# A change to a kernel

A Trainium2 kernel in raw Bass. Each change is traced through the code before it is run; then its result is given, and at the end why.

## The inputs

From the reference program:

~~~python
D_MODEL = 1024
BATCH = 1
SEQ = 1024
DEPTH = 1
N_META = 16
GRID_W = 64
BRANCH_W = D_MODEL // 2
D_MIX = 3 * BRANCH_W
NORM_EPS = 1e-6
NA_HD = 64
NA_HEADS = BRANCH_W // NA_HD
WIN_R = 8
WIN_C = 16
GLA_HEADS = 4
GLA_DV = BRANCH_W // GLA_HEADS
GLA_DK = GLA_DV // 2
GLA_KW = GLA_HEADS * GLA_DK
GLA_LR = 16
GLA_NORMALIZER = 16.0
GLA_CHUNK = 64
GLA_NORM_EPS = 1e-5
RW_N = 64
RW_HEADS = BRANCH_W // RW_N
RW_W_LORA = 64
RW_A_LORA = 64
RW_V_LORA = 32
RW_GN_EPS = 64e-5
CONV_W = 3
NA_COLS = 4 * BRANCH_W
GLA_COLS = 2 * GLA_KW + 2 * BRANCH_W + 2 * GLA_LR
RW_SHIFT_COLS = 3 * BRANCH_W + 2 * RW_W_LORA + 2 * RW_A_LORA
RW_COLS = RW_SHIFT_COLS + BRANCH_W
P_IN = NA_COLS + GLA_COLS + RW_COLS
_first_inputs = first_inputs
_narrow_inputs = first_inputs
DEPTH_2 = 2
N_MIXERS = 2
HEAD_DIM = 64
N_Q_HEADS = D_MODEL // HEAD_DIM
N_KV_HEADS = N_Q_HEADS // 4
GQA_GROUP = N_Q_HEADS // N_KV_HEADS
WINDOW = 128
BLOCK = 128
ROT_DIM = HEAD_DIM // 4
ROPE_THETA = 500000.0
def setup_inputs(seed=0):
    out = dict(first_inputs(seed))
    for name, value in second_inputs(seed + 1).items():
        if name != "x":
            out[name + "_2"] = value
    return out
def setup_inputs(seed=0):
    import zlib
    import numpy as np
    out = dict(_drawn_inputs(seed))
    spreads = {}
    factors = {'attn_sink_2': 64.0, 'lru_b_rgate_2': 55.421, 'lru_b_igate_2': 33.595}
    for name, (base, spread) in spreads.items():
        noise = np.random.default_rng([zlib.crc32(name.encode()), seed]).standard_normal(out[name].shape)
        drawn = base * np.exp(spread * noise) if base else spread * noise
        out[name] = __import__('jax').numpy.asarray(drawn.astype(out[name].dtype))
    for name, factor in factors.items():
        out[name] = (out[name] * factor).astype(out[name].dtype)
    return out
~~~

## The kernel

This version passes the check below. Parts that the changes do not touch are left out, as marked.

~~~python
from contextlib import ExitStack, contextmanager
import numpy as np
import concourse.bass as bass
from concourse import mybir
F32 = mybir.dt.float32
I32 = mybir.dt.int32
U32 = mybir.dt.uint32
ALU = mybir.AluOpType
ACT = mybir.ActivationFunctionType
AX = mybir.AxisListType
P = 128
D = 1024
KD = D // P
SEQ = 1024
# ... lines 15 to 18 left out
COLS = X0 + SEQ
NT = SEQ // P
NC = SEQ // CH
# ... lines 22 to 27 left out
HALF = (slice(0, 64), slice(64, 128))
# ... lines 29 to 32 left out
RB = 4
# ... lines 34 to 42 left out
        self.sem, self.n = sem, 0
    def up(self, by=1):
        self.n += by
        return self.sem, by
    def now(self):
        return self.sem, self.n
# ... lines 49 to 86 left out
    gp, done = k.nc.gpsimd, k.constants_done
# ... lines 88 to 95 left out
        gp.affine_select(out=ap, in_=ap, compare_op=ALU.is_ge, fill=0.0, base=base, pattern=[[col, cols]],
                         channel_multiplier=part).then_inc(*done.up())
# ... lines 98 to 113 left out
def block_one_norm(k, c, ps, io, hnT, sb):
    nc = k.nc
    with stage(k, sb) as st:
# ... lines 117 to 126 left out
        col = [slice(X0 + t * P, X0 + (t + 1) * P) for t in range(NT)] + [slice(M0, X0)]
# ... lines 128 to 191 left out
    for j, (col, n) in enumerate(spans):
# ... lines 193 to 206 left out
def attention_branch(k, c, ps, io, hnT, mix, sb):
    nc = k.nc
    with stage(k, sb) as st:
        NP, RING, TILES = BW // P, 4, 16
# ... lines 211 to 226 left out
        gate = st.sb("na_gate", [P, NP, SEQ])
# ... lines 228 to 283 left out
        def setup_gpsimd(gp):
# ... lines 285 to 294 left out
            near, far = slice(0, 8), slice(8, 16)
# ... lines 296 to 401 left out
        def fill_tensor(pe, t, part):
# ... lines 403 to 410 left out
            elif lo < 48:
# ... lines 412 to 417 left out
        def scores_tensor(pe, t):
# ... lines 419 to 422 left out
            for i in (2 * t, 2 * t + 1):
                p, rb, w = item(i)
                queries = slice(CH * (i % TILES), CH * (i % TILES) + CH)
# ... lines 426 to 475 left out
        def span_scalar(ac, kind, p, j):
# ... lines 477 to 485 left out
            elif kind == K:
# ... lines 487 to 516 left out
        def gate_scalar(ac, p):
            for j in range(2):
                s = at[G, p][1] + j
                ac.wait_ge(projected.sem, s + 1)
                ac.activation(gate[:, p, 512 * j:512 * j + 512], bank_of(s)[:, :], ACT.Sigmoid).then_inc(*sig.up())
# ... lines 522 to 558 left out
        def gate_vector(ve, p):
            for j in range(2):
                s = slice(512 * j, 512 * j + 512)
                ve.wait_ge(sig.sem, 2 * p + j + 1)
                ve.tensor_tensor(gate[:, p, s], bank_of(at[G, p][1] + j)[:, :], gate[:, p, s], ALU.mult).then_inc(*gated.up())
        def out_vector(ve, i):
# ... lines 565 to 568 left out
            out, gt = (t[:, 4 * CH * rb:4 * CH * (rb + 1)].rearrange("p (y x c) -> p y x c", y=4, x=4)[:, :, w, :]
                       for t in (oT[p % 2], gate[:, p, :]))
# ... lines 571 to 575 left out
        def vector(ve):
# ... lines 577 to 612 left out
            for j in range(2):
                s = slice(512 * j, 512 * j + 512)
                ve.wait_ge(*gated.now())
                ve.tensor_tensor(oT[(NP - 1) % 2][:, s], oT[(NP - 1) % 2][:, s], gate[:, NP - 1, s], ALU.mult).then_inc(*finished.up())
# ... lines 617 to 630 left out
def chunk_sums(ve, out, x, keep, d):
    if d == 0:
        return [ve.tensor_tensor_scan(out[:, :], keep[:, 0, :], x[:, :], 0.0, ALU.mult, ALU.add)]
    back = slice(COLS - 1, X0 - 1, -1)
# ... lines 635 to 641 left out
def by_chunk(ap):
    return ap.rearrange("p (c t) -> p c t", t=CH)
def gla_branch(k, c, ps, io, hnT, mix, sb):
    nc = k.nc
    with stage(k, sb) as st:
        PAIRS, GROUPS = 2, NC // RB
# ... lines 648 to 650 left out
        gd, up = st.sb("gla_gd", [48, COLS]), st.sb("gla_up", [48, 2 * P])
# ... lines 652 to 654 left out
        lw, cum, tmp, qe, ke = ([st.sb(f"gla_{n}{d}", [P, COLS]) for d in range(2)]
                                for n in ("log_decay", "sums", "tmp", "qe", "ke"))
        dec = [[st.sb(f"gla_dec{x}{d}", [P, NC + 1]) for d in range(2)] for x in range(2)]
        kT, A = [st.sb(f"gla_kt{x}", [P, 2, RB, CH]) for x in range(2)], st.sb("gla_at", [P, 2, NC, CH])
        S = [st.sb(f"gla_state{d}", [P, NC + 2, P]) for d in range(2)]
        mask = st.sb("gla_mask", [P, 2, CH])
        gate, o = st.sb("gla_gate", [P, 2, SEQ]), st.sb("gla_out", [P, 2, SEQ])
# ... lines 662 to 665 left out
        grown, ended = st.sem("grown"), st.sem("ended")
# ... lines 667 to 670 left out
        mix_out = [st.sem(f"mix_out{p}") for p in range(PAIRS)]
# ... lines 672 to 678 left out
        units += [("gate", p, j, h) for p in range(2) for h in range(2) for j in range(2)]
# ... lines 680 to 697 left out
        def tokens(ch):
            return slice(CH * ch, CH * ch + CH)
# ... lines 700 to 702 left out
        for p in range(PAIRS):
            blocks += [("k", p, base + 256 + p * P), ("q", p, base + p * P)]
        for p in range(PAIRS):
            blocks += [("gate", 2 * p + h, base + 2 * BW + p * 256 + h * P) for h in range(2)]
        block_of = {(kind, p): i for i, (kind, p, _) in enumerate(blocks)}
        def last_unit(i):
            kind, p, _ = blocks[i]
            return number[("k", p, 2, 0) if kind == "k" else ("q", p, 1, 0) if kind == "q" else ("gate", p // 2, 1, p % 2)]
# ... lines 711 to 722 left out
        def store(sp, p):
            for j in range(2):
                for h in range(2):
                    s = slice(512 * j, 512 * j + 512)
                    sp.wait_ge(normed.sem, 4 * p + 2 * j + h + 1)
                    sp.dma_start(mix[2 * p + 4 + h][:, s], o[:, h, s]).then_inc(*mix_out[p].up(16))
        def sync(sp):
# ... lines 730 to 741 left out
            for p in range(PAIRS):
                store(sp, p)
            for p in range(PAIRS):
                sp.wait_ge(mix_out[p].sem, 64)
        def gpsimd(gp):
# ... lines 747 to 754 left out
            for p in range(PAIRS):
# ... lines 756 to 785 left out
        def block_tensor(pe, kind, p, j, h=0):
            i = block_of[kind, 2 * p + h if kind == "gate" else p]
# ... lines 788 to 846 left out
        def sum_tensor(pe, p):
            for j in range(2):
                for h in range(2):
                    claim(pe, "sum", p, j, h)
                    pe.wait_ge(squared.sem, 4 * p + 2 * j + h + 1)
                    pe.matmul(bank("sum", p, j, h)[:, :], c["ones"][:, :],
                              tmp[h][:, 512 * j:512 * j + 512]).then_inc(*made.up())
        def tensor(pe):
# ... lines 855 to 879 left out
            block_tensor(pe, "gate", 0, 0, 0)
            scores_tensor(pe, 1, 0)
            block_tensor(pe, "gate", 0, 1, 0)
            outer_tensor(pe, 1, 0)
            scores_tensor(pe, 1, 1)
            block_tensor(pe, "gate", 0, 0, 1)
            outer_tensor(pe, 1, 1)
            scores_tensor(pe, 1, 2)
            block_tensor(pe, "gate", 0, 1, 1)
            outer_tensor(pe, 1, 2)
            scores_tensor(pe, 1, 3)
            block_tensor(pe, "gate", 1, 0, 0)
            outer_tensor(pe, 1, 3)
            scores_tensor(pe, 1, 4)
            block_tensor(pe, "gate", 1, 1, 0)
            outer_tensor(pe, 1, 4)
            for j in range(2):
                block_tensor(pe, "gate", 1, j, 1)
# ... lines 898 to 900 left out
        def v_scalar(ac, p, j):
            ready(ac, "v", p, j, 0)
            n = len(chunks_of(j))
            chunks, b = slice(chunks_of(j)[0], chunks_of(j)[-1] + 1), bank("v", p, j, 0)[:, 0:n * P].rearrange("p (c v) -> p c v", v=P)
# ... lines 905 to 907 left out
        def log_scalar(ac, p, d):
            ac.wait_ge(lowered.sem, 2 * p + d + 1)
            s = slice(M0, COLS)
            ac.activation(tmp[d][:, s], tmp[d][:, s], ACT.Exp).then_inc(*logged.up())
            ac.wait_ge(*logged.now())
            ac.activation(tmp[d][:, s], tmp[d][:, s], ACT.Ln, bias=1.0).then_inc(*logged.up())
        def grow_scalar(ac, p, d):
            ac.wait_ge(summed.sem, 3 * p + 1 + 2 * d)
            ends, out = by_chunk(cum[d][:, :]), dec[p][d]
# ... lines 917 to 921 left out
            ac.activation(lw[d][:, :], cum[d][:, :], ACT.Exp, scale=-1.0 / 16).then_inc(*grown.up())
            ac.wait_ge(*ended.now())
            ac.activation(cum[d][:, :], cum[d][:, :], ACT.Exp, scale=1.0 / 16).then_inc(*grown.up())
# ... lines 925 to 933 left out
        def square_scalar(ac, p, half):
            ac.wait_ge(read.sem, 2 * p + half + 1)
            for h in range(2):
                ac.activation(tmp[h][:, 512 * half:512 * half + 512], ps[3 + 2 * half + h][:, :], ACT.Square).then_inc(*squared.up())
        def root_scalar(ac, p):
            for j in range(2):
                for h in range(2):
                    s = slice(512 * j, 512 * j + 512)
                    ready(ac, "sum", p, j, h)
                    ac.activation(tmp[h][:, s], bank("sum", p, j, h)[:, :], ACT.Ln, bias=eps[:, 0:1],
                                  scale=1.0 / P).then_inc(*done("sum", p, j, h))
                    ac.wait_ge(*emptied_by("sum", p, j, h))
                    ac.activation(tmp[h][:, s], tmp[h][:, s], ACT.Exp, scale=-0.5).then_inc(*rooted.up())
        def gate_scalar(ac, p, j, h):
            ready(ac, "gate", p, j, h)
            if p:
                ac.wait_ge(scaled.sem, 4)
            ac.activation(gate[:, h, 512 * j:512 * j + 512], bank("gate", p, j, h)[:, :], ACT.Sigmoid).then_inc(*sig.up())
# ... lines 952 to 1000 left out
        def lower_vector(ve, p, d):
            s = slice(M0, COLS)
            for b in range(3):
                ve.wait_ge(*emptied_by("low", p, b, d))
            ve.scalar_tensor_tensor(tmp[d][:, s], lw[d][:, s], -1.0, lw[d][:, s], ALU.mult, ALU.min).then_inc(*lowered.up())
        def sums_vector(ve, p, d):
            s = slice(M0, COLS)
            ve.wait_ge(logged.sem, 4 * p + 2 * d + 2)
            ve.scalar_tensor_tensor(lw[d][:, s], lw[d][:, s], 0.0, tmp[d][:, s], ALU.min, ALU.subtract).then_inc(*logsig.up())
# ... lines 1010 to 1013 left out
        def key_vector(ve, p, j):
            col, n = SPANS[j]
            ready(ve, "k", p, j, 0)
            for d in range(2):
                ve.wait_ge(grown.sem, 4 * p + 2 * d + 1)
                ve.tensor_tensor(ke[d][:, col:col + n], bank("k", p, j, 0)[:, 0:n], lw[d][:, col:col + n],
                                 ALU.mult).then_inc(*done("k", p, j, 0))
        def query_vector(ve, p, j):
            col, n = SEQ_SPANS[j]
            ready(ve, "q", p, j, 0)
            for d in range(2):
                ve.wait_ge(grown.sem, 4 * p + 2 * d + 2)
# ... lines 1026 to 1040 left out
        def chain_vector(ve, p):
            ve.wait_ge(*decayed.now())
            for i in range(NC - 1):
                for d, old, new in ((0, 1 + i, 2 + i), (1, NC - i, NC - 1 - i)):
                    if i:
                        ve.wait_ge(chain.sem, 30 * p + 2 * i + d - 1)
                    ve.scalar_tensor_tensor(S[d][:, new, :], S[d][:, old, :], dec[p][d][:, old:old + 1], S[d][:, new, :],
                                            ALU.mult, ALU.add).then_inc(*chain.up())
        def out_vector(ve, p, half):
            s = slice(512 * half, 512 * half + 512)
# ... lines 1051 to 1056 left out
        def gate_vector(ve, p, j, h):
            s = slice(512 * j, 512 * j + 512)
            ve.wait_ge(sig.sem, 4 * p + 2 * h + j + 1)
            ve.tensor_tensor(gate[:, h, s], bank("gate", p, j, h)[:, :], gate[:, h, s], ALU.mult).then_inc(*done("gate", p, j, h))
        def norm_vector(ve, p):
            for j in range(2):
                for h in range(2):
                    s = slice(512 * j, 512 * j + 512)
                    ve.wait_ge(rooted.sem, 4 * p + 2 * j + h + 1)
                    ve.wait_ge(*emptied_by("gate", p, j, h))
                    ve.tensor_tensor(tmp[h][:, s], tmp[h][:, s], gate[:, h, s], ALU.mult).then_inc(*scaled.up())
                    ve.wait_ge(*scaled.now())
                    ve.wait_ge(*o_copied.now())
                    ve.scalar_tensor_tensor(o[:, h, s], o[:, h, s], ng[:, 0:1], tmp[h][:, s], ALU.mult,
                                            ALU.mult).then_inc(*normed.up())
        def vector(ve):
# ... lines 1073 to 1109 left out
            norm_vector(ve, 0)
# ... lines 1111 to 1120 left out
            norm_vector(ve, 1)
# ... lines 1122 to 1129 left out
def rwkv_branch(k, c, ps, io, hnT, mix, sb):
    nc = k.nc
    with stage(k, sb) as st:
        PAIRS, GROUPS, FULL = 4, 5, 4
# ... lines 1134 to 1136 left out
        KB, AR = ([st.sb(f"rw_{n}{d}", [P, NC + 1, P]) for d in range(2)] for n in ("kb", "ar"))
        gate, bonus, y = full("gate", SEQ), full("bonus", SEQ), full("y", SEQ)
# ... lines 1139 to 1142 left out
        vec = {n: st.sb(f"rw_{n}c", [P, 4]) for n in ("k_k", "k_a", "one_k_a", "r_k", "ln_g", "ln_b")}
        dec = [[st.sb(f"rw_dec{x}{d}", [P, NC + 1]) for d in range(2)] for x in range(2)]
        S, eps = st.sb("rw_state", [P, 2, CH]), st.sb("rw_eps", [P, 1])
# ... lines 1146 to 1149 left out
        s0 = slice(M0, COLS)
        g, small_in, small_done = st.sem("rw_setup"), st.sem("rw_small_in"), st.sem("rw_small_done")
        w_in = [st.sem(f"rw_w_in{i}") for i in range(3)]
        projected, copied, mixed_in, ranked, lora, tanhed = (st.sem(n) for n in (
            "projected", "raw_copied", "convolved", "low_rank", "lora", "tanhed"))
        padded, summed, excluded, grown, first_grown, ended, alpha_k, alpha_meta = (st.sem(n) for n in (
            "padded", "summed", "excluded", "grown", "first_grown", "ended", "alpha_k", "alpha_meta"))
        squared, totalled, capped, rooted, keyed, scaled_r, built = (st.sem(n) for n in (
            "squared", "totalled", "capped", "rooted", "keyed", "scaled_r", "kb_ar_built"))
# ... lines 1159 to 1172 left out
        n_sum, n_cent, n_sq, n_var, n_root, n_chain, n_done = (st.sem(n) for n in (
            "gn_sum", "gn_centred", "gn_squared", "gn_var", "gn_root", "gn_chain", "gn_done"))
        mix_out = st.sem("mix_out")
        class Lane:
# ... lines 1177 to 1198 left out
            def cols(self, d):
                return slice(self.first[d], self.first[d] + self.n)
        K_ = lambda d: HALF[d]
        B_ = lambda d: HALF[1 - d]
        slot_k = lambda d: slice(CH * d, CH * d + CH)
        slot_b = lambda d: slice(CH - CH * d, 2 * CH - CH * d)
        sa, sr = slice(0, CH), slice(CH, 2 * CH)
# ... lines 1206 to 1210 left out
        def norm_tmp(p, i):
            return work[(p + 1) % 2][:, COLS + 512 * i:COLS + 512 * i + 512]
# ... lines 1213 to 1219 left out
        def setup_gpsimd(gp):
# ... lines 1221 to 1226 left out
            for i, h in enumerate(HALF):
                for d, sign in ((0, 1), (1, -1)):
                    select(m_sc[d][h, sa], CH, -1, sign, -sign)
                    select(m_sc[d][h, sr], CH, 0, sign, -sign)
# ... lines 1231 to 1240 left out
        def prepare_gpsimd(gp, p):
            if p:
                gp.wait_ge(*eyed.now())
            (excl0, _, excl1, _), raw_z, raw_x, (kx, kk, _), tmp = temps(p)
            edges = [raw_z[:, M0:M0 + 1], raw_z[:, COLS + 1:COLS + 2], excl0[:, 0:M0], excl1[:, 0:M0],
                     raw_x[:, M0:M0 + 1], raw_x[:, COLS + 1:COLS + 2], kx[:, 0:M0], kk[:, 0:M0]]
            if p:
                gp.wait_ge(ds_made.sem, GROUPS * p - 1)
            for t in edges[0:4 if p else 8]:
                gp.memset(t, 0.0).then_inc(*padded.up())
            for d, excl in enumerate((excl0, excl1)):
                gp.wait_ge(summed.sem, 3 * p + 1 + 2 * d)
                gp.tensor_tensor(excl, temps(p)[0][2 * d + 1], excl, ALU.subtract).then_inc(*excluded.up())
            if p:
                gp.wait_ge(ds_made.sem, GROUPS * p)
                for t in edges[4:]:
# ... lines 1257 to 1266 stand in the diff
            for d in range(2):
                gp.tensor_tensor(L.TT[B_(d)], L.SC[B_(d), d, :, :, sa],
                                 eye[B_(d), :].unsqueeze(1).unsqueeze(1).broadcast_to([CH, 2, L.n, CH]),
                                 ALU.add).then_inc(*eyed.up())
        def gpsimd(gp):
            for p in range(PAIRS):
                prepare_gpsimd(gp, p)
                for q in range(GROUPS):
                    group_gpsimd(gp, GROUPS * p + q)
        def load_small(sp):
            for name, t in (("rw_conv", conv), ("rw_w0", w0), ("rw_a0", a0)):
                sp.dma_start(t[:, :, :].rearrange("p a b -> p (a b)"), io[name + "_cols"]).then_inc(*small_in.up(16))
            for n in ("k_k", "k_a", "r_k", "ln_g", "ln_b"):
# ... lines 1280 to 1282 left out
        def sync(sp):
            cols = [RW0 + 3 * BW, RW0 + 3 * BW + P]
            ends = [3, 6]
            for p in range(PAIRS):
# ... lines 1287 to 1292 left out
                    sp.dma_start(wb[i % 3][:, :, :], w3[:, :, col:col + P]).then_inc(*w_in[i % 3].up(16))
                if i == 2:
                    load_small(sp)
                if i >= 10 and i % 4 == 2:
                    store(sp, i // 4 - 2)
            sp.wait_ge(projected.sem, ends[15])
            sp.dma_start(k.first[0][:, :, :].rearrange("p k c -> p (k c)"), io["w_out"][0][0:P, :]).then_inc(*k.first_in[0].up(16))
            sp.wait_ge(projected.sem, ends[16])
            sp.dma_start(k.first[1][:, :, :].rearrange("p k c -> p (k c)"), mix[0]).then_inc(*k.first_in[1].up(16))
            store(sp, PAIRS - 2)
            store(sp, PAIRS - 1)
            sp.wait_ge(mix_out.sem, 32 * PAIRS)
        def store(sp, p):
            for i in range(2):
                s = slice(512 * i, 512 * i + 512)
                sp.wait_ge(n_done.sem, 2 * p + i + 1)
                sp.dma_start(mix[p + 8][:, s], y[:, s]).then_inc(*mix_out.up(16))
        def block_tensor(pe, i, banks, spans, parts=None):
            if i < 2:
                pe.wait_ge(*ahead[i])
            else:
                pe.wait_ge(w_in[i % 3].sem, 16 * (i // 3 + (i % 3 == 2)))
            for j, (col, n) in spans:
                lo, hi = parts or (0, KD)
                for d in range(lo, hi):
                    m = pe.matmul(banks[j][:, 0:n], wb[i % 3][:, d, :], hnT[:, d, col:col + n], start=d == 0,
                                  stop=d == KD - 1)
                if hi == KD:
                    m.then_inc(*projected.up())
        def lora_tensor(pe, p, items):
            bank = Lane(GROUPS * p).bank
            for i in items:
                which, j, d = i // 6, i % 6 // 2, i % 2
                col, n = SPANS[j]
                if i < 3:
                    if p == 0:
                        pe.wait_ge(copied.sem, 9)
                        pe.wait_ge(tanhed.sem, 1)
                        pe.wait_ge(mixed_in.sem, 6)
# ... lines 1332 to 1345 left out
        def r_tensor(pe, p, j, lo=0, hi=KD):
            if lo == 0:
                if p == 0:
                    pe.wait_ge(copied.sem, 4 + j)
                elif j == 0:
                    pe.wait_ge(p_ready.sem, GROUPS * p)
                elif j == 1:
# ... lines 1353 to 1372 left out
        def bonus_tensor(pe, p):
            pe.wait_ge(bonus_in.sem, 2 * p + 2)
            if p:
                pe.wait_ge(n_root.sem, 4 * p)
# ... lines 1377 to 1384 left out
        def norm_var_tensor(pe, p):
            for i in range(2):
                pe.wait_ge(n_sq.sem, 2 * p + i + 1)
                pe.matmul(ps[6 + i][:, :], c["halves"][:, :], norm_tmp(p, i)).then_inc(*n_var.up())
        def scores_tensor(pe, G, d):
            L = Lane(G)
            if d == 0:
                if L.q == 0:
                    pe.wait_ge(built.sem, 6 * (L.p + 1))
                    pe.wait_ge(scaled_r.sem, 2 * (L.p + 1))
                    pe.wait_ge(mixed_in.sem, 6 + 9 * (L.p + 1))
                elif L.q == 1:
# ... lines 1397 to 1403 left out
            for i in range(L.n):
                for h in range(2):
                    x = pe.matmul(L.bank[h][:, i * P:i * P + P], KB[d][HALF[h], L.first[d] + i, :],
                                  AR[d][HALF[h], L.first[d] + i, :])
            x.then_inc(*scored.up())
        def powers_tensor(pe, G, second):
# ... lines 1410 to 1412 left out
            elif L.q >= 2:
                pe.wait_ge(q_ready.sem, 2 * (G - 1))
            for i in range(L.n):
                for h, d in (((1, 0), (0, 1)) if second else ((0, 0), (1, 1))):
                    x = pe.matmul(L.tall(2)[B_(d), h, i, :], AR[d][HALF[h], L.first[d] + i, sa],
                                  KB[d][HALF[h], L.first[d] + i, slot_b(d)])
            x.then_inc(*(p0_made if second else p0_first).up())
        def a_tensor(pe, G):
            L = Lane(G)
            pe.wait_ge(inv_masked.sem, G + 1)
            for i in range(L.n):
                for d in range(2):
                    x = pe.matmul(L.tall(2)[B_(d), :, i, :], AR[d][:, L.first[d] + i, sa], c["ident"][:, :])
# ... lines 1426 to 1448 left out
        def square_wait(pe, G, e):
# ... lines 1450 to 1456 left out
            elif e == 1:
# ... lines 1458 to 1534 left out
        def last_level_and_akv_tensor(pe, G):
            L, N = Lane(G - 1), Lane(G)
# ... lines 1537 to 1539 left out
            old, new = L.units(), N.units()
            for u in range(len(new)):
                if u < len(old):
                    x = inverse_unit(pe, L, 5, *old[u])
                    if u == len(old) - 1:
# ... lines 1545 to 1558 left out
        def first_level_and_wu_tensor(pe, G):
            L, N = Lane(G - 1), Lane(G)
            old, new = L.units(), N.units()
            square_tensor(pe, G, 1)
            pe.wait_ge(tt_added.sem, 5 * (G - 1) + 5)
            for u in range(len(new)):
# ... lines 1565 to 1567 left out
                if u < len(old):
                    x = wu_unit(pe, L, 0, *old[u])
                    if u == len(old) - 1:
                        x.then_inc(*w_made.up())
            inverse_wait(pe, G, 1)
            for u in range(len(new)):
# ... lines 1574 to 1576 left out
                if u < len(old):
                    x = wu_unit(pe, L, 1, *old[u])
                    if u == len(old) - 1:
                        x.then_inc(*u_made.up())
        def qpd_tensor(pe, G):
# ... lines 1582 to 1584 left out
            for second, (q_pairs, p_pairs) in enumerate(((across, along), (along, across))):
                if second:
                    pe.wait_ge(qp_first.sem, G + 1)
                for i in range(L.n):
                    for d, h in q_pairs:
                        q = pe.matmul(L.flat(2)[HALF[h], d, i, :], L.W[B_(d), h, i, :], L.SC[B_(d), d, h, i, sr])
# ... lines 1591 to 1611 left out
            for d in range(2):
                for i in range(L.n):
                    for h in range(2):
                        x = pe.matmul(y_bank[HALF[h], d, i, :], L.VU[:, d, h, i, :], L.SC[:, d, h, i, sr])
# ... lines 1616 to 1633 left out
        def between_tensor(pe, p):
            G, old, new = GROUPS * p - 1, p > 0, p < PAIRS
            if old:
# ... lines 1637 to 1647 left out
            if old:
# ... lines 1649 to 1652 left out
            if old:
# ... lines 1654 to 1656 left out
            if old:
                qpd_tensor(pe, G)
            elif new:
                lora_tensor(pe, p, range(12))
            for i in range(4):
# ... lines 1662 to 1664 left out
                if old:
# ... lines 1666 to 1669 left out
            if old:
# ... lines 1671 to 1673 left out
            if old:
# ... lines 1675 to 1680 left out
        def tensor(pe):
            for i in range(2):
                block_tensor(pe, i, ps[3 * i:3 * i + 3], enumerate(SPANS))
            for p in range(PAIRS):
# ... lines 1685 to 1734 left out
            between_tensor(pe, PAIRS)
# ... lines 1736 to 1739 left out
        def lora_scalar(ac, p):
            bank, (sig0, _, sig1, _) = Lane(GROUPS * p).bank, temps(p)[0]
            for i in range(12):
# ... lines 1743 to 1748 left out
                elif j == 0:
                    ac.activation(KB[d][:, 0, slot_b(d)][:, M0:], bank[i % 3][:, 0:META], ACT.Sigmoid,
                                  bias=bias).then_inc(*alpha_meta.up())
                    ac.activation(KB[d][:, 1:1 + (n - META) // CH, slot_b(d)], by_chunk(bank[i % 3][:, META:n]), ACT.Sigmoid,
                                  bias=bias).then_inc(*lora.up())
                else:
                    ac.activation(KB[d][:, col // CH:(col + n) // CH, slot_b(d)], by_chunk(bank[i % 3][:, 0:n]), ACT.Sigmoid,
                                  bias=bias).then_inc(*lora.up())
        def grow_scalar(ac, p, d):
            excl, csum = temps(p)[0][2 * d:2 * d + 2]
            ac.wait_ge(summed.sem, 3 * p + 1 + 2 * d)
            ac.activation(KB[d][:, :, slot_k(d)], by_chunk(csum), ACT.Exp, scale=DECAY).then_inc(*grown.up())
            ends, out = by_chunk(csum), dec[p % 2][d]
# ... lines 1762 to 1766 left out
        def alpha_scalar(ac, p, d):
            excl, col = temps(p)[0][2 * d], slice(p, p + 1)
            ac.wait_ge(excluded.sem, 2 * p + d + 1)
            ac.activation(AR[d][:, :, sa], by_chunk(excl), ACT.Exp, scale=-DECAY).then_inc(*first_grown.up())
# ... lines 1771 to 1773 left out
            ac.activation(by_chunk(excl), KB[d][:, :, slot_b(d)], ACT.Identity, bias=vec["one_k_a"][:, col],
# ... lines 1775 to 1812 left out
        def norm_root_scalar(ac, p):
            for i in range(2):
                t = norm_tmp(p, i)
                ac.wait_ge(n_var.sem, 2 * p + i + 1)
                ac.activation(t, ps[6 + i][:, :], ACT.Ln, bias=eps[:, 0:1], scale=1.0 / CH).then_inc(*n_root.up())
                ac.wait_ge(*n_root.now())
                ac.activation(t, t, ACT.Exp, scale=-0.5).then_inc(*n_root.up())
        def between_scalar(ac, p):
            G, old, new = GROUPS * p - 1, p > 0, p < PAIRS
# ... lines 1822 to 1824 left out
            if old:
# ... lines 1826 to 1829 left out
            if old and new:
                lora_scalar(ac, p)
            if old:
                m_scalar(ac, G, 5)
            if old and new:
                ac.preload_act_table_set("natural_log_exp_and_others")
                grow_scalar(ac, p, 0)
            if old:
# ... lines 1838 to 1840 left out
            if new and not old:
# ... lines 1842 to 1844 left out
            if new:
# ... lines 1846 to 1848 left out
                ac.wait_ge(mixed_in.sem, 6 + 9 * p + 3)
                ac.activation(kk[:, s0], kx[:, s0], ACT.Square, scale=vec["k_k"][:, p:p + 1]).then_inc(*squared.up())
                if old:
                    ac.wait_ge(q_ready.sem, 2 * G + 2)
                for d in range(2):
                    ac.activation(AR[d][:, :, sr], by_chunk(temps(p)[0][2 * d + 1]), ACT.Exp, scale=-DECAY).then_inc(*grown.up())
# ... lines 1855 to 1860 left out
            if old:
                if not new:
                    ac.preload_act_table_set("natural_log_exp_and_others")
                for i in range(2):
                    ac.wait_ge(n_cent.sem, 2 * (p - 1) + i + 1)
                    ac.activation(norm_tmp(p - 1, i), y[:, 512 * i:512 * i + 512], ACT.Square).then_inc(*n_sq.up())
# ... lines 1867 to 1869 left out
        def gate_scalar(ac, p, i):
            if p:
                ac.wait_ge(n_done.sem, 2 * p)
            ac.wait_ge(projected.sem, spans_done(p, 2) + i + 1)
            ac.activation(gate[:, 512 * i:512 * i + 512], Lane(GROUPS * p + 1).bank[i][:, :], ACT.Sigmoid).then_inc(*sig.up())
        def scalar(ac):
# ... lines 1876 to 1878 left out
            ac.wait_ge(mixed_in.sem, 3)
# ... lines 1880 to 1882 left out
            for p in range(PAIRS):
# ... lines 1884 to 1905 left out
            between_scalar(ac, PAIRS)
        def convolve(ve, out, blk, raw, copies):
            tap = lambda i: conv[:, i, blk:blk + 1]
            ve.wait_ge(copied.sem, copies)
            ve.tensor_scalar(out[:, s0], raw[:, 1 + M0:1 + COLS], tap(1), None, ALU.mult).then_inc(*mixed_in.up())
            ve.wait_ge(*mixed_in.now())
            ve.scalar_tensor_tensor(out[:, s0], raw[:, M0:COLS], tap(0), out[:, s0], ALU.mult, ALU.add).then_inc(*mixed_in.up())
            ve.wait_ge(*mixed_in.now())
            ve.scalar_tensor_tensor(out[:, s0], raw[:, 2 + M0:2 + COLS], tap(2), out[:, s0], ALU.mult,
                                    ALU.add).then_inc(*mixed_in.up())
# ... lines 1916 to 1951 left out
        def qpd_vector(ve, G):
            L = Lane(G)
            ve.wait_ge(q_made.sem, G + 1)
            for d in range(2):
                ve.tensor_tensor(L.Q[:, d], L.flat(2)[:, d], AR[d][:, L.cols(d), sr], ALU.add).then_inc(*q_ready.up())
# ... lines 1957 to 1997 left out
                    ve.tensor_tensor(part[HALF[0]], bank[HALF[1]], part[HALF[0]], ALU.add)
                    ve.tensor_tensor(part[HALF[1]], bank[HALF[0]], part[HALF[1]], ALU.add).then_inc(*y_added.up())
                else:
                    ve.tensor_tensor(part, bank, part, ALU.add).then_inc(*y_added.up())
        def growth_vector(ve, p, d):
            ve.wait_ge(grown.sem, 4 * p + (1 + d))
            ve.wait_ge(alpha_k.sem, 2 * p + d + 1)
            ve.tensor_tensor(KB[d][:, :, slot_b(d)], KB[d][:, :, slot_b(d)], KB[d][:, :, slot_k(d)],
                             ALU.mult).then_inc(*keyed.up())
        def key_vector(ve, p, d):
            excl, kx = temps(p)[0][2 * d], temps(p)[3][0]
            ve.wait_ge(alpha_k.sem, 2 * p + d + 1)
# ... lines 2010 to 2025 stand in the diff
                (excl0, _, excl1, _), raw_z, raw_x, (kx, kk, nrm), tmp = temps(p)
            if old:
                mt_vector(ve, G, 4)
                tt_vector(ve, G, 3)
                chain_vector(ve, G - 1, 0)
                chain_vector(ve, G - 1, 1)
                m5_vector(ve, G)
                tt_vector(ve, G, 4)
                chain_vector(ve, G - 1, 2)
                if new:
                    sums_vector(ve, p, 0)
                chain_vector(ve, G - 1, 3)
# ... lines 2038 to 2042 left out
            elif new:
                ve.wait_ge(padded.sem, 8)
            if old:
                qpd_vector(ve, G)
            if new:
                convolve(ve, kx, p + 4, raw_z, copies_done(p, 0))
                if not old:
                    for d in range(2):
                        sums_vector(ve, p, d)
            for i in range(4):
                if old:
# ... lines 2054 to 2056 left out
            if old:
                y_vector(ve, G, True)
            if new:
                for d, excl in enumerate((excl0, excl1)):
                    ve.wait_ge(mixed_k.sem, 2 * p + d + 1)
                    ve.wait_ge(keyed.sem, 3 * p + d + 1)
                    ve.tensor_tensor(KB[d][:, :, slot_k(d)], KB[d][:, :, slot_k(d)], by_chunk(excl),
# ... lines 2064 to 2068 left out
            if old:
                for i in range(2):
                    s = slice(512 * i, 512 * i + 512)
# ... lines 2072 to 2074 left out
                                            ALU.add).then_inc(*n_cent.up())
            if new:
                convolve(ve, r, p, raw_x, copies_done(p, 1))
                ve.wait_ge(rooted.sem, 2 * p + 2)
                ve.scalar_tensor_tensor(kk[:, s0], kx[:, s0], vec["k_k"][:, p:p + 1], nrm[:, s0], ALU.mult,
                                        ALU.mult).then_inc(*keyed.up())
                ve.wait_ge(*keyed.now())
                for d in range(2):
                    ve.tensor_tensor(KB[d][:, :, slot_b(d)], KB[d][:, :, slot_b(d)], by_chunk(kk), ALU.mult).then_inc(*built.up())
                    ve.wait_ge(first_grown.sem, 2 * p + d + 1)
                    ve.scalar_tensor_tensor(AR[d][:, :, sa], by_chunk(kk), -1.0, AR[d][:, :, sa], ALU.mult,
                                            ALU.mult).then_inc(*built.up())
# ... lines 2087 to 2096 stand in the diff
                ve.wait_ge(n_done.sem, 2 * p)
            for i in range(2):
                s = slice(512 * i, 512 * i + 512)
                ve.wait_ge(bonused.sem, 2 * p + i + 1)
                ve.tensor_tensor(bonus[:, s], ps[6 + i][:, :], v[:, X0 + 512 * i:X0 + 512 * i + 512], ALU.mult).then_inc(*bonus_out.up())
        def gate_vector(ve, p, i):
            s = slice(512 * i, 512 * i + 512)
            ve.wait_ge(sig.sem, 2 * p + i + 1)
            ve.tensor_tensor(gate[:, s], Lane(GROUPS * p + 1).bank[i][:, :], gate[:, s], ALU.mult).then_inc(*gated.up())
        def vector(ve):
            ve.wait_ge(small_in.sem, 16 * 10)
            ve.tensor_scalar(vec["one_k_a"][:, :], vec["k_a"][:, :], -1.0, 1.0, ALU.mult, ALU.add).then_inc(*small_done.up())
            ve.tensor_scalar(vec["r_k"][:, :], vec["r_k"][:, :], 0.5, None, ALU.mult).then_inc(*small_done.up())
            ve.wait_ge(small_done.sem, 2)
            convolve(ve, twd, 12, temps(0)[1], 3)
            convolve(ve, ad, 13, temps(0)[2], 6)
            ve.wait_ge(g.sem, g.n)
            for p in range(PAIRS):
# ... lines 2115 to 2122 stand in the diff
                    mt_vector(ve, G, 1)
                    if q:
                        tt_vector(ve, G - 1, 5)
                    tt_vector(ve, G, 1)
                    if q:
                        u_vector(ve, G - 1)
                    else:
                        gate_vector(ve, p, 0)
                    mt_vector(ve, G, 3)
                    tt_vector(ve, G, 2)
                    if q:
                        qpd_vector(ve, G - 1)
# ... lines 2135 to 2155 left out
            between_vector(ve, PAIRS)
# ... lines 2157 to 2162 left out
def load_out_project(sp, src, blocks, w, wt, xt, src_in, w_in, taken, beside=lambda t: None):
# ... lines 2164 to 2189 left out
def block_one_out(k, ps, io, mix, X, sb):
    nc = k.nc
    with stage(k, sb) as st:
# ... lines 2193 to 2225 left out
        def tensor(pe):
            def product(t, h, b):
                at, cols = slice(t * P, (t + 1) * P), slice(512 * h, 512 * h + 512)
# ... lines 2229 to 2250 left out
        def vector(ve):
            for t in range(NT):
                s = stat[t % 2]
                ve.wait_ge(h_in[t % 4].sem, 16 * (t // 4 + 1))
                for h in range(2):
                    c = slice(512 * h, 512 * h + 512)
# ... lines 2257 to 2267 left out
        def scalar(ac):
# ... lines 2269 to 2272 left out
            for t in range(NT):
                s = stat[t % 2]
                for h in range(2):
                    c = slice(512 * h, 512 * h + 512)
# ... lines 2277 to 2320 left out
def windowed_attention(k, c, ps, io, X, mix, sb):
    nc = k.nc
    with stage(k, sb) as st:
        HQ, HD, PAIRS = 16, 64, 8
# ... lines 2325 to 2332 left out
        raw, tmp = (x[:, :, :].rearrange("p k c -> p (k c)") for x in k.first)
        y, ln_g, ln_b = (cos, sin), raw, tmp
        kT, qT = st.sb("ak", [P, 2, SEQ]), st.sb("aq", [P, PAIRS, SEQ])
# ... lines 2336 to 2350 left out
        items = [(i % 3, i // PAIRS, i % PAIRS) for i in range(NT * PAIRS)]
# ... lines 2352 to 2374 left out
        def setup_sync(sp):
# ... lines 2376 to 2398 left out
            sp.dma_start(ln_g[:, :], io["ln_mix_g_2"][0].partition_broadcast(P)).then_inc(*ln_in.up(16))
            sp.dma_start(ln_b[:, :], io["ln_mix_b_2"][0].partition_broadcast(P)).then_inc(*ln_in.up(16))
# ... lines 2401 to 2403 left out
        def side(s):
            return slice(512 * (s % 2), 512 * (s % 2) + 512)
        def tokens_of(s):
            return slice(512 * (ORDER[s] % 2), 512 * (ORDER[s] % 2) + 512)
# ... lines 2408 to 2411 left out
        def product_tensor(pe, s, lo, hi):
            m = ORDER[s]
            t = m // 2
            if lo == 0:
# ... lines 2416 to 2421 left out
                elif s >= 4:
# ... lines 2423 to 2428 left out
        def turn_tensor(pe, s):
# ... lines 2430 to 2434 left out
            elif s >= 2:
# ... lines 2436 to 2468 left out
        def sin_vector(ve, s):
            ve.wait_ge(turned.sem, s + 1)
            ve.tensor_tensor(tmp[:, side(s)], turn_bank(s)[:, :], sin[:, tokens_of(s)], ALU.mult).then_inc(*sined.up())
            ve.wait_ge(*sined.now())
            ve.wait_ge(cosined.sem, s + 1)
            ve.tensor_tensor(part(ORDER[s]), part(ORDER[s]), tmp[:, side(s)], ALU.add).then_inc(*rotated.up())
# ... lines 2475 to 2481 left out
        def tensor(pe):
            pe.wait_ge(rotated.sem, LATE)
            pe.wait_ge(vtaken.sem, NT)
            for i in range(STEPS):
                if i in late_turn:
                    turn_tensor(pe, late_turn[i])
                if out_step(i):
# ... lines 2489 to 2492 left out
                    if b0 == 0:
                        pe.wait_ge(o_taken.sem, PAIRS * (t + 1))
# ... lines 2495 to 2568 left out
        def vector(ve):
            ve.wait_ge(g.sem, g.n)
            ve.wait_ge(rotated.sem, LATE)
            for i in range(STEPS):
# ... lines 2573 to 2596 left out
                if out_step(i) and out_step(i)[2] == 6:
                    t, half, _ = out_step(i)
                    s = slice(512 * half, 512 * half + 512)
# ... lines 2600 to 2612 left out
                if t == NT - 1:
                    ve.wait_ge(*meaned.now())
                    ve.wait_ge(*out_taken.now())
                    ve.scalar_tensor_tensor(X[:, t, :], y[t % 2][:, :], lst[:, 3:4], ln_g, ALU.add, ALU.mult).then_inc(*scaled.up())
                    ve.wait_ge(*scaled.now())
                    ve.wait_ge(rooted.sem, NT)
                    ve.scalar_tensor_tensor(X[:, t, :], X[:, t, :], lst[:, 5:6], ln_b, ALU.mult, ALU.add).then_inc(*stored_last.up())
# ... lines 2620 to 2624 left out
                if t is not None and t < NT - 1:
# ... lines 2626 to 2628 left out
                    ve.tensor_tensor(y[t % 2][:, :], y[t % 2][:, :], ln_g[:, :], ALU.mult).then_inc(*scaled.up())
        def gpsimd(gp):
# ... lines 2631 to 2638 left out
            for i in range(STEPS):
# ... lines 2640 to 2644 left out
                if t is not None and t < NT - 1:
# ... lines 2646 to 2648 left out
                    gp.tensor_tensor(X[:, t, :], y[t % 2][:, :], ln_b[:, :], ALU.add).then_inc(*stored.up())
# ... lines 2650 to 2659 left out
def lru(k, c, ps, io, X, mix, sb):
    nc = k.nc
    with stage(k, sb) as st:
        BLK, N = 256, 4
# ... lines 2664 to 2673 left out
        y, ln_g = [wide(wb[0][:, :, :]), wide(wb[1][:, :, :])], wide(wb[2][:, :, :])
        ln_b = wg[:, :, :, :, :].rearrange("p a b c f -> p (a b c f)")[:, 0:D]
        wo = xT
        w3 = w_blocks(io["lru_w_in_2"][0])
        small_in, zeroed, series, grown = st.sem("l_small_in"), st.sem("l_zeroed"), st.sem("l_series"), st.sem("l_series_exp")
# ... lines 2679 to 2698 left out
        def setup_scalar(ac):
            ac.wait_ge(series.sem, 1)
            ac.activation(sm[0][:, :, :], sm[0][:, :, :], ACT.Exp).then_inc(*grown.up())
            ac.wait_ge(zeroed.sem, 2)
        def setup_vector(ve):
# ... lines 2704 to 2707 left out
            ve.wait_ge(grown.sem, 1)
# ... lines 2709 to 2728 left out
        def sync(sp):
# ... lines 2730 to 2750 left out
            sp.dma_start(ln_g, io["ln_mix_g_2"][1].partition_broadcast(P)).then_inc(*ln_in.up(16))
            sp.wait_ge(gated_in.sem, 64)
            sp.dma_start(ln_b, io["ln_mix_b_2"][1].partition_broadcast(P)).then_inc(*ln_in.up(16))
# ... lines 2754 to 2801 left out
        def scalar(ac):
# ... lines 2803 to 2814 left out
            def gelu_sigmoid(n):
                for x in range(2):
                    for j, (col, w) in enumerate(HALVES):
                        s = slice(col, col + w)
# ... lines 2819 to 2861 left out
        def vector(ve):
# ... lines 2863 to 2888 left out
            for n in range(N):
# ... lines 2890 to 2902 left out
                for u, (x, z) in enumerate(lanes):
                    at = 0 if z == 0 else SEQ - 1
                    back = slice(0, SEQ) if z == 0 else slice(SEQ - 1, None, -1)
# ... lines 2906 to 2916 left out
            for t in range(NT):
# ... lines 2918 to 2922 left out
                for h in range(2):
                    cols = slice(512 * h, 512 * h + 512)
# ... lines 2925 to 2933 left out
                ve.scalar_tensor_tensor(X[:, t, :], y[t % 2], s[:, 3:4], ln_g, ALU.add, ALU.mult).then_inc(*scaled.up())
                ve.wait_ge(*scaled.now())
                ve.wait_ge(rstd.sem, t + 1)
                ve.scalar_tensor_tensor(X[:, t, :], X[:, t, :], s[:, 5:6], ln_b, ALU.mult, ALU.add).then_inc(*stored.up())
# ... lines 2938 to 2952 left out
def moe(k, c, ps, io, layer, X, rows, out, sb):
    nc = k.nc
    with stage(k, sb) as st:
# ... lines 2956 to 2989 left out
        grown, y_out, eps = st.sem("grown"), [st.sem(f"y_rows_out{i}") for i in range(2)], st.sb("ln_eps", [P, 1])
# ... lines 2991 to 3016 left out
        def tensor(pe):
            pe.matmul(ps[7][:, 0:P], c["ones"][:, :], c["before"][:, :]).then_inc(*placed.up())
            for k in range(NT + 2):
# ... lines 3020 to 3042 left out
                if k >= 2:
# ... lines 3044 to 3047 left out
                    elif k >= 4:
# ... lines 3049 to 3113 left out
        def scalar(ac):
# ... lines 3115 to 3138 left out
            def scaled_rows():
                for t in range(NT):
# ... lines 3141 to 3143 left out
                    ac.activation(x, X[:, t, :], ACT.Copy, scale=ALPHA).then_inc(*grown.up())
                    ac.wait_ge(*grown.now())
# ... lines 3146 to 3244 left out
        def vector(ve):
            ve.tensor_reduce(aff[:, 0, NE:], c["after"][:, :], AX.X, ALU.add).then_inc(*numbered.up())
# ... lines 3247 to 3278 left out
            def round_of_eight(i):
                s = slice(8 * i, 8 * i + 8)
# ... lines 3281 to 3292 left out
            def act(e, h):
                s = slice(HALF_FF * h, HALF_FF * h + HALF_FF)
# ... lines 3295 to 3381 left out
            for h in range(2):
                s = slice(512 * h, 512 * h + 512)
# ... lines 3384 to 3529 left out
~~~

## The check

Each version is built for the chip and then run in the instruction-level simulator with its race detector on. The run must end, and the outputs must be finite and agree with the reference within bounds. A version can fail by a data race, a semaphore race, a deadlock, NaN or inf, wrong values, a read of memory that it has not written, or a refusal by the build. The simulator fills memory that was never written with NaN and refuses most reads of bytes that still belong to an earlier tile. The race detector takes semaphore waits and drains, with what follows from them, as order. Queue order serves between TensorE's matmuls and transposes, except in the row-tile case below; on another engine it does not order a compute instruction's write after an earlier compute instruction's read, whatever the distance. It also counts as data races, when nothing orders them, two engines on one PSUM bank and 32-partition quadrant, reads included; two matmuls from different row tiles of one tiling mode into one bank and quadrant; and two Pool instructions in which different Q7 cores both read or both write the same 16 partitions, the cores being counted from each operand's start partition. A wait on an engine's compute instruction covers its earlier compute instructions. Most reads of SBUF or PSUM bytes last written under another tensor's name are refused, padding included.

## Change 1, to the kernel above

~~~diff
--- before.py
+++ after.py
@@ -1257,10 +1257,6 @@
                     gp.memset(t, 0.0).then_inc(*padded.up())
             gp.wait_ge(mixed_k.sem, 2 * p + 2)
             gp.tensor_tensor(tmp, excl0[:, X0:], excl1[:, X0:], ALU.add).then_inc(*bonus_in.up())
-            gp.wait_ge(mixed_in.sem, 6 + 9 * p + 6)
-            for d in range(2):
-                gp.wait_ge(grown.sem, 4 * p + 3 + d)
-                gp.tensor_tensor(AR[d][:, :, sr], AR[d][:, :, sr], by_chunk(r[:, :]), ALU.mult).then_inc(*scaled_r.up())
         def group_gpsimd(gp, G):
             L = Lane(G)
             gp.wait_ge(masked.sem, 4 * G + 4)
@@ -2010,16 +2006,15 @@
             ve.wait_ge(mixed_in.sem, 6 + 9 * p + 3)
             ve.wait_ge(padded.sem, 8 * p + 8)
             ve.tensor_tensor(excl, kx, excl, ALU.mult).then_inc(*mixed_k.up())
-        def norm_vector(ve, p):
+        def norm_vector(ve, p, i):
             col = lambda n: vec[n][:, p:p + 1]
-            for i in range(2):
-                s, tmp = slice(512 * i, 512 * i + 512), norm_tmp(p, i)
-                ve.wait_ge(n_root.sem, 4 * p + 2 * i + 2)
-                ve.scalar_tensor_tensor(y[:, s], y[:, s], col("ln_g"), tmp, ALU.mult, ALU.mult).then_inc(*n_chain.up())
-                ve.wait_ge(*n_chain.now())
-                ve.scalar_tensor_tensor(y[:, s], y[:, s], col("ln_b"), bonus[:, s], ALU.add, ALU.add).then_inc(*n_chain.up())
-                ve.wait_ge(*n_chain.now())
-                ve.tensor_tensor(y[:, s], y[:, s], gate[:, s], ALU.mult).then_inc(*n_done.up())
+            s, tmp = slice(512 * i, 512 * i + 512), norm_tmp(p, i)
+            ve.wait_ge(n_root.sem, 4 * p + 2 * i + 2)
+            ve.scalar_tensor_tensor(y[:, s], y[:, s], col("ln_g"), tmp, ALU.mult, ALU.mult).then_inc(*n_chain.up())
+            ve.wait_ge(*n_chain.now())
+            ve.scalar_tensor_tensor(y[:, s], y[:, s], col("ln_b"), bonus[:, s], ALU.add, ALU.add).then_inc(*n_chain.up())
+            ve.wait_ge(*n_chain.now())
+            ve.tensor_tensor(y[:, s], y[:, s], gate[:, s], ALU.mult).then_inc(*n_done.up())
         def between_vector(ve, p):
             G, old, new = GROUPS * p - 1, p > 0, p < PAIRS
             if new:
@@ -2087,10 +2082,13 @@
                 ve.wait_ge(bonus_in.sem, 2 * p + 1)
                 ve.wait_ge(*mixed_in.now())
                 ve.scalar_tensor_tensor(tmp, tmp, vec["r_k"][:, p:p + 1], r[:, X0:], ALU.mult, ALU.mult).then_inc(*bonus_in.up())
-            if old:
-                norm_vector(ve, p - 1)
-            if new:
+                for d in range(2):
+                    ve.wait_ge(grown.sem, 4 * p + 3 + d)
+                    ve.tensor_tensor(AR[d][:, :, sr], AR[d][:, :, sr], by_chunk(r[:, :]), ALU.mult).then_inc(*scaled_r.up())
                 convolve(ve, v, p + 8, raw_z, copies_done(p, 2))
+            elif old:
+                for i in range(2):
+                    norm_vector(ve, p - 1, i)
         def bonus_vector(ve, p):
             ve.wait_ge(*mixed_in.now())
             if p:
@@ -2115,8 +2113,12 @@
                 between_vector(ve, p)
                 G = GROUPS * p
                 masks_vector(ve, G, 0)
+                if p:
+                    norm_vector(ve, p - 1, 1)
                 masks_vector(ve, G, 1)
                 powers_vector(ve, G)
+                if p:
+                    norm_vector(ve, p - 1, 0)
                 bonus_vector(ve, p)
                 for q in range(GROUPS):
                     G = GROUPS * p + q
~~~

### Trace

1. The diff, hunk by hunk.
 - `prepare_gpsimd`: loses the `mixed_in` wait, the two `grown` waits and the two `AR[d][:, :, sr]` multiplies by `r`, which raised `scaled_r`.
 - `norm_vector`: takes `i` and does one 512-column half. It touches `y`, `bonus`, `gate`, `norm_tmp`, `n_root`, `n_chain` and `n_done`.
 - `between_vector`: with `new`, gains the two `AR` multiplies on the Vector engine. The norm of pair p-1 leaves it, except for the final call, under `elif old`. The `v` convolve stays in the `new` branch.
 - `vector`: for p > 0 emits `norm_vector(ve, p - 1, 1)` after `masks_vector(ve, G, 0)`, and `norm_vector(ve, p - 1, 0)` after `powers_vector`.

2. Moved multiply: are its operands ready? `AR[d][:, :, sr]` is written by ScalarE with `grown.up()`. The waits are `4 * p + 3 + d`: 3 and 4 at p=0, 15 and 16 at p=3, the same as those removed. `growth_vector` uses 4p+1 and 4p+2, so 4p+3 and 4p+4 belong to the `sr` exponentials. `r` comes from `convolve(ve, r, p, raw_x, ...)`, and `ve.wait_ge(*mixed_in.now())` stands just before the `tmp` multiply, with no later `mixed_in` increment emitted before the new lines. Those waits cover `r`.

3. Is the multiply legal, and does its consumer still wait? Both inputs and the output are SBUF tensors over 128 partitions, all starting at quadrant 0, so the different-quadrant hazard does not arise. `scaled_r.up()` still fires twice per pair, so `pe.wait_ge(scaled_r.sem, 2 * (L.p + 1))` needs 2 at p=0 and 8 at p=3, and these are the totals. The last reader of the old `sr` values, `qpd_vector`, raises `q_ready`; ScalarE waits `q_ready.sem, 2 * G + 2` before rewriting `sr`. The move closes.

4. Does removing the GpSimd block drop an ordering needed elsewhere? The waits that went with it are `mixed_in` 6+9p+6 and `grown` 4p+3+d. The next Pool work, `group_gpsimd`, starts with `gp.wait_ge(masked.sem, 4 * G + 4)`, and masking follows scores, which wait `built`, `scaled_r` and `mixed_in` 6+9(p+1). That is a later point than both removed waits, so Pool regains the order through `masked`.

5. Does `norm_vector` still get its inputs when moved later? For i=1 it waits `n_root.sem, 4 * (p-1) + 4`; at p=1 that is 4. `norm_root_scalar` raises `n_root` twice per half, so 4 means both halves of pair 0 are complete. For i=0 it then waits 2, already met. The `n_chain.now()` values are taken in emission order, one after each instruction, and remain exact.

6. Could the delay close a deadlock? `bonus_vector` waits `n_done.sem, 2 * p`, and both halves precede it in program order: 2 at p=1. `gate_scalar` waits the same count before overwriting `gate`. Its position in `scalar` is left out, and so is the part of `masks_vector` that waits on other engines; no cycle is visible in the printed lines. `gate_vector(ve, p, 0)`, which consumes `sig`, comes later on the Vector queue than both norms. `bonus` is rewritten only in `bonus_vector`, after `n_done` reaches 2p.

7. Does `norm_tmp(p - 1, i)` survive until its moved read? It is `work[p % 2]` past `COLS`. The layout of `temps` and the later writers of `work` are left out, so this is not decided here.

8. Does the reversed half order agree with those who count `n_done`? The consumer is `store`:
 `sp.wait_ge(n_done.sem, 2 * p + i + 1)` then `sp.dma_start(mix[p + 8][:, s], y[:, s])` with `s = slice(512 * i, 512 * i + 512)`.
 For pair 0, i=0, the wait is 1 and the transfer reads `y[:, 0:512]`. In the new order at p=1, `norm_vector(ve, 0, 1)` runs first: it writes `y[:, 512:1024]` and raises `n_done` from 0 to 1. `norm_vector(ve, 0, 0)`, which writes `y[:, 0:512]` three times, raises it to 2 only after `masks_vector(ve, G, 1)` and `powers_vector`. So value 1 stands for half 1, while the store takes it for half 0.

9. Middle trip, p=2: half 1 of pair 1 takes `n_done` to 3, and `store(sp, 1)` with i=0 waits 2*1+0+1 = 3 and reads half 0. Last such trip, p=3: half 1 of pair 2 takes it to 5, and `store(sp, 2)` with i=0 waits 5 and reads half 0. Pair 3 is normed by the `elif old` loop in order 0, 1, giving 7 then 8, and matches `store(sp, 3)`.

10. Could some other wait on the sync queue hold the store until both halves are done? Before `store(sp, PAIRS - 2)`, the queue waits `projected.sem, ends[16]`. Blocks 0 and 1 are the shared ones and each pair has four, so 14 to 17 belong to pair 3, with 16 the third. Its product is what the `v` convolve needs through `copies_done(p, 2)`, since `gate_scalar` takes its blocks after `spans_done(p, 2)`. That convolve precedes both norms of pair 2 on the Vector queue. So this wait is met before the norm begins and says nothing about half 0. The `k.first` transfer between them carries no wait on the Vector engine.

11. Is there an order the other way, making Vector wait for the store before it writes half 0? `norm_vector` waits only on `n_root` and its own `n_chain`. No `mix_out` wait appears between the two halves in the printed lines of `vector`. A `mix_out` wait there could not have the right sense without stalling the norm on its own store; the unseen parts of `masks_vector` and `powers_vector` are not relied upon. The DMA read of `y[:, 0:512]` and the three Vector writes to the same bytes are therefore unordered. The Trainium skill's DMA page gives the completion semaphore as the only ordering a transfer offers, and no instruction before those writes is shown waiting on it.

12. How does it show first? The read by the i=0 store is released after half 1, and the write of half 0 follows several masks and powers later. This is a conflicting read and write in SBUF with no semaphore between them, from pair 0 onward. The stored values would also be un-normalised, but the race detector reports at the access, before any comparison of outputs.

13. Weighing. The moved `AR` multiply is fully covered by steps 2 to 4. The reversed half order against an ascending `n_done` count is certain on the printed lines for pairs 0, 1 and 2. The unseen `work` layout is only a possible second fault. The forecast is a data race on `y[:, 0:512]` between the store's DMA and the Vector engine, first for pair 0.

Verdict before the run: it fails with a data race (chance of passing: 4 in 100).

### Result

The version failed with a data race.

~~~text
RaceCondition: Single-core race (core 0)
READ(rw_y_5) without proper synchronization with prior op WRITE(rw_y_5) which is DVE instruction #764, but this READ is only synchronized with DVE instructions through #760. The current op is SDMA packets on HWDGE queue of SP (qSPDynamicHW) engines 0,1,2,3,4,5,6,7,8,9,10,11,12,13,14,15 (#139 on engine 0).
Prior Instruction I-16167 : DVE TensorScalarPtr wait:S[gn_root_5]>=2 out=[dt.float32@rw_y_5_set:[[1024, 128], [1, 512]]] in=[dt.float32@rw_y_5_set:[[1024, 128], [1, 512]], dt.float32@rw_ln_gc_5_set:[[4, 128], [1, 1]], dt.float32@rw_lane1_5_set+1088:[[7680, 128], [1, 512]]] op0=AluOpType.mult reverse0=False op1=AluOpType.mult reverse1=False apply_transpose=False is_tensor_scalar_addr=False is_scalar_tensor_tensor=True is_tensor_tensor_scan=False negate_second_output=False  update:S[gn_chain_5]++1
Current Instruction I-5691 :  SP DMACopy wait:S[gn_done_5]>=1 out=[dt.float32@mix_set+1048576:[[1024, 128], [1, 512]]] in=[dt.float32@rw_y_5_set:[[1024, 128], [1, 512]]] queue=qSPDynamicHW mode=Copy oob_is_err=True cce_op=AluOpType.bypass single_packet=False ant_dge_precooked=True  update:S[mix_out_5]+=16
~~~

## Trying a fix

Step 8 found it. The store waits `gn_done_5` >= 1, which covers DVE only through #760; #764, waiting `gn_root_5` >= 2, begins half 0. A repair must count half 0 first. Issuing both halves before the second mask likely also spares `norm_tmp` from lane reuse.

~~~diff
--- before.py
+++ after.py
@@ -2115,9 +2115,8 @@
                 masks_vector(ve, G, 0)
                 if p:
-                    norm_vector(ve, p - 1, 1)
+                    for i in range(2):
+                        norm_vector(ve, p - 1, i)
                 masks_vector(ve, G, 1)
                 powers_vector(ve, G)
-                if p:
-                    norm_vector(ve, p - 1, 0)
                 bonus_vector(ve, p)
                 for q in range(GROUPS):
~~~

For every pair, `n_done` now reaches 2p+1 after half 0 and 2p+2 after half 1, as `store` expects. The totals stay the same, and both halves still precede `bonus_vector`. The norm stays behind the first mask, and the multiply stays on the Vector engine. The remaining risk is the left-out lane layout: `masks_vector(ve, G, 0)` might already overwrite `norm_tmp`, a fault that the reported race would have hidden. Chance of passing: 77 in 100.

The patched version passed the check.

The run confirms the half order as the fault, and the patch cures it, with no wait added; it was not run on a chip. It gives up part of the change: half 0's place behind `masks_vector(ve, G, 1)` and `powers_vector` on the Vector queue. "A repair must count half 0 first" is too strict: by the counts, `store` could instead wait for 2p+2 before either half, or, for pairs 0 to 2, send half 1 first. "Likely also spares `norm_tmp`" is a guess at the left-out lane layout, which this run does not test alone.

## Why change 1 failed

One counting semaphore tells a waiter how many increments came, not which piece raised them; where a wait takes a count for a particular piece, the order in which the pieces are raised must agree with it. The rule follows from the wait in `store` and from the Trainium skill's DMA page, by which a transfer is ordered by the semaphore its issuer waits on. Before the change, `for i in range(2)` in `norm_vector` kept the two in step. A chip could send unfinished `y` (not run).

The trace in hindsight. The forecast was right, and step 8 decided it. Steps 8 and 9 recount correctly: 1, 3 and 5 are early, 7 and 8 match.

Step 12 overstates: "The stored values would also be un-normalised". The accesses are merely unordered, and the message lists #764 as the prior op, so in that run half 0 had at least its first multiply before the read.

Step 10 rests on left-out lines for which block feeds the `v` convolve, and step 4 for masking after scores. Step 10 also weighs only `store(sp, PAIRS - 2)`: the stores of pairs 0 and 1 stand in the loop of `sync` behind lines 1287 to 1292, which are left out. So "certain on the printed lines for pairs 0, 1 and 2" in step 13 is too strong; the message settles it for pair 0.

The doubts of step 6 (a cycle) and step 7 (`norm_tmp` surviving) are settled in the simulator for the patched version, where both halves come before `masks_vector(ve, G, 1)`. That run does not settle step 7 for a half 0 left after `powers_vector`.

To carry over. When a change reverses the order in which pieces raise one counting semaphore, recheck every wait that equates a count with a particular piece, such as a store of half `i` at `2 * p + i + 1`.
